# A change to a kernel

A Trainium2 kernel in raw Bass. Each change is traced through the code before it is run; then its result is given, and at the end why.

## The inputs

From the reference program:

~~~python
D_MODEL = 1024
BATCH = 1
SEQ = 1024
DEPTH = 2
GRID_W = 64
CTX_LEN = 256
HEAD_DIM = 64
GROUP_HEADS = 4
GROUP_WIDTH = GROUP_HEADS * HEAD_DIM
N_MIXERS = 4
MIX_WIDTH = N_MIXERS * GROUP_WIDTH
KV_HEADS = 2
KV_GROUPS = GROUP_HEADS // KV_HEADS
KV_WIDTH = KV_HEADS * HEAD_DIM
GDN_CONV = 3
GDN_CHUNK = 64
HGRN_CHUNK = 16
Q_BLOCK = 128
WINDOW = 128
ROPE_THETA = 10000.0
D_FF = 2816
FFN_CONV = 3
N_MOD = 6
EPS = 1e-6
NEG = -1e30
F32 = jnp.float32
IN_SIZES = (
    3 * GROUP_WIDTH,
    GROUP_WIDTH,
    2 * GROUP_HEADS,
    2 * GROUP_HEADS,
    GROUP_WIDTH,
    2 * KV_WIDTH,
    GROUP_WIDTH,
    2 * KV_WIDTH,
    GROUP_WIDTH,
    2 * GROUP_WIDTH,
    GROUP_WIDTH,
    GROUP_WIDTH,
)
IN_WIDTH = sum(IN_SIZES)
kernel_name = 'hybrid_parallel_heads_dit_block'
_drawn_inputs = setup_inputs
def setup_inputs(seed: int = 0) -> dict:
    key = jax.random.key(seed)
    ks = jax.random.split(key, 25)
    def normal(k, shape, scale):
        return jax.random.normal(k, shape, F32) * scale
    def gain(k, shape):
        return 1.0 + 0.05 * jax.random.normal(k, shape, F32)
    dt = jnp.exp(jax.random.uniform(ks[14], (DEPTH, 2, GROUP_HEADS), F32, math.log(1e-3), math.log(1e-1)))
    return {
        'x': normal(ks[0], (BATCH, SEQ, D_MODEL), 1.0),
        'c': normal(ks[1], (BATCH, D_MODEL), 1.0),
        'ctx': normal(ks[2], (BATCH, CTX_LEN, D_MODEL), 1.0),
        'c_ctx': normal(ks[3], (D_MODEL,), 1.0),
        'ada_w': normal(ks[4], (DEPTH, D_MODEL, N_MOD * D_MODEL), D_MODEL ** -0.5),
        'ada_b': normal(ks[5], (DEPTH, N_MOD * D_MODEL), 0.02),
        'norm_pre_mix': gain(ks[6], (DEPTH, D_MODEL)),
        'norm_post_mix': gain(ks[7], (DEPTH, D_MODEL)),
        'norm_pre_ffn': gain(ks[8], (DEPTH, D_MODEL)),
        'norm_post_ffn': gain(ks[9], (DEPTH, D_MODEL)),
        'w_in': normal(ks[10], (DEPTH, D_MODEL, IN_WIDTH), D_MODEL ** -0.5),
        'w_out': normal(ks[11], (DEPTH, MIX_WIDTH, D_MODEL), MIX_WIDTH ** -0.5),
        'gdn_conv_w': normal(ks[12], (DEPTH, GDN_CONV, 3 * GROUP_WIDTH), GDN_CONV ** -0.5),
        'gdn_a_log': jnp.log(jax.random.uniform(ks[13], (DEPTH, 2, GROUP_HEADS), F32, 1.0, 16.0)),
        'gdn_dt_bias': dt + jnp.log(-jnp.expm1(-dt)),
        'gdn_norm': gain(ks[15], (DEPTH, HEAD_DIM)),
        'attn_q_norm': gain(ks[16], (DEPTH, HEAD_DIM)),
        'attn_k_norm': gain(ks[17], (DEPTH, HEAD_DIM)),
        'swa_sink': normal(ks[18], (DEPTH, GROUP_HEADS), 0.5),
        'hgrn_lb_raw': normal(ks[19], (DEPTH, 2, GROUP_WIDTH), 0.5),
        'hgrn_norm': gain(ks[20], (DEPTH, HEAD_DIM)),
        'ffn_w_up': normal(ks[21], (DEPTH, D_MODEL, 2 * D_FF), D_MODEL ** -0.5),
        'ffn_conv_w': normal(ks[22], (DEPTH, FFN_CONV, 2 * D_FF), FFN_CONV ** -0.5),
        'ffn_conv_b': normal(ks[23], (DEPTH, 2 * D_FF), 0.02),
        'ffn_w_down': normal(ks[24], (DEPTH, D_FF, D_MODEL), D_FF ** -0.5),
    }
def setup_inputs(seed=0):
    import zlib
    import numpy as np
    out = dict(_drawn_inputs(seed))
    spreads = {}
    factors = {'gdn_norm': 2.953,
     'attn_q_norm': 8.0,
     'attn_k_norm': 8.0,
     'swa_sink': 59.076,
     'hgrn_lb_raw': 7.213,
     'hgrn_norm': 2.904,
     'ffn_conv_b': 4.096}
    for name, (base, spread) in spreads.items():
        noise = np.random.default_rng([zlib.crc32(name.encode()), seed]).standard_normal(out[name].shape)
        drawn = base * np.exp(spread * noise) if base else spread * noise
        out[name] = jnp.asarray(drawn.astype(out[name].dtype))
    for name, factor in factors.items():
        out[name] = (out[name] * factor).astype(out[name].dtype)
    return out
~~~

## The kernel

This version passes the check below. Parts that the changes do not touch are left out, as marked.

~~~python
from contextlib import ExitStack
import numpy as np
import concourse.bass as bass
from concourse import mybir
ALU = mybir.AluOpType
ACT = mybir.ActivationFunctionType
F32 = mybir.dt.float32
F32R = mybir.dt.float32r
U32 = mybir.dt.uint32
BF16 = mybir.dt.bfloat16
AX_X = mybir.AxisListType.X
P = 128
D_MODEL = 1024
SEQ = 1024
CTX = 256
T = SEQ + CTX
DEPTH = 2
HD = 64
H = 4
KD = D_MODEL // P
NT = T // P
# ... lines 22 to 29 left out
T_HF, T_HI, T_BK, T_BV, T_CK, T_CV, T_GK, T_GV, T_GQ, T_Z, T_BQ, T_CQ, T_HQ, T_HG, T_BETA = (
# ... lines 31 to 68 left out
C_SIN = C_COS + SEQ
NC = C_SIN + SEQ
N_BASE = C_EYE
N_MIX = C_BAND
SEGS = ((0, 512), (512, 512), (1024, 256))
def constants():
# ... lines 75 to 96 left out
    pos = np.arange(SEQ)
# ... lines 98 to 100 left out
    c[:, C_COS:C_COS + SEQ] = np.cos(ang.astype(np.float64))[:, pair].T
    c[:, C_SIN:C_SIN + SEQ] = np.sin(ang.astype(np.float64))[:, pair].T * np.where(i % 2, 1, -1)[:, None]
    return c
class Chip:
# ... lines 105 to 113 left out
    def sb(self, stack, name, shape, dt=F32, side=None):
        return stack.enter_context(self.nc.sbuf_tensor(f"{name}_{self.count}", shape, dt, side=side))
# ... lines 116 to 119 left out
    def banks(self, stack, name, n):
        return stack.enter_context(self.nc.psum_tensor(f"{name}_{self.count}", [P, n * 512], F32))
    def sem(self, stack, name):
        return stack.enter_context(self.nc.semaphore(f"{name}_{self.count}"))
    def sems(self, stack, name, n):
        return [self.sem(stack, f"{name}{i}") for i in range(n)]
    def mark(self, name):
        if name not in self.lent:
            if len(self.lent) == len(self.marks):
                self.marks.append(Mark(self.sem(self.whole, f"mark{len(self.marks)}")))
# ... lines 130 to 143 left out
        self.sem, self.base = sem, 0
    def at(self, n):
        return self.base + n
# ... lines 147 to 217 left out
def token_parts(n):
    return [(0, SEQ, 0)] + ([(SEQ, n, 1)] if n > SEQ else [])
# ... lines 220 to 226 left out
class Norm:
    def __init__(self, k, st, n, m_shift, m_scale, sq, acc, r, ps, spill=None, ada=None):
# ... lines 229 to 254 left out
    def scalar(self, act, between):
# ... lines 256 to 263 left out
        else:
# ... lines 265 to 277 left out
            for i, place in enumerate(self.ada_sums):
                ins = act.activation(self.ada_rows[:, i, :], place, ACT.Copy)
# ... lines 280 to 361 left out
        for lo, w in SEGS:
# ... lines 363 to 373 left out
    def ada_products(self, pe, first, last):
        if first == 0:
            pe.wait_ge(self.cond_done.sem, self.cond_done.at(1))
        for i in range(first, last):
            pe.wait_ge(self.ada_in[i].sem, self.ada_in[i].at(16))
            for c, place in enumerate(self.ada_sums):
                mm = pe.matmul(place, self.k.cond[:, i, :], self.ada_place(i)[:, c * 512:(c + 1) * 512],
# ... lines 381 to 394 left out
def input_projection_phase(k, a, layer):
    with k.phase() as st:
# ... lines 397 to 401 left out
        ps = [k.banks(st, f"ps{s}", 3) for s in range(2)]
# ... lines 403 to 408 left out
        n_own = SEQ if layer == DEPTH - 1 else T
# ... lines 410 to 417 left out
        if layer == 0:
            early = k.h[:, :, :].rearrange("p t n -> p (t n)").rearrange("p (i c) -> p i c", c=2 * D_MODEL)
            late = ada_w[:, :, :, :].rearrange("p s n c -> p s (n c)")
            extra = k.banks(st, "ada_sums", 2)
# ... lines 422 to 599 left out
def conv_parts(n):
    return [(0, SEQ)] + ([(SEQ, n)] if n > SEQ else [])
def gate_phase(k, o, oT_tile, z_tile, gain_col, n, ahead=None):
    with k.phase() as st:
# ... lines 604 to 607 left out
        ps = [k.banks(st, f"ps{s}", 3) for s in range(2)]
        z_in, sq_done, sum_done, ln_done, root_done, gain_done, gated_done, closed = (
            k.mark(m) for m in "z_in sq_done sum_done ln_done root_done gain_done gated_done closed".split())
        with k.nc.Block() as block:
# ... lines 612 to 629 left out
            def _(pe):
                for s in range(2):
                    pe.wait_ge(sq_done.sem, sq_done.at(s + 1))
                    for lo, w in SEGS[0:2 if n == SEQ else 3]:
# ... lines 634 to 651 left out
def chunk_of(d, i):
    return (i + NT - CTX // P) % NT if d == 0 else NT - 1 - i
def gdn_rows_phase(k, qkv, bg):
    with k.phase() as st:
        sq = k.sb(st, "sq", [P, 4, T])
        ps = [k.banks(st, f"ps{s}", 3) for s in range(2)]
# ... lines 658 to 746 left out
def gdn_mixer_phase(k, qkv, bg_rows, out, with_ctx):
    with k.phase() as st:
# ... lines 749 to 759 left out
        last = [bg_rows[:, 2 * P * d:2 * P * (d + 1)].rearrange("q (r a f) -> q r a f", r=2, a=2) for d in range(2)]
# ... lines 761 to 769 left out
        after = k.sb(st, "after", [P, 2, NT, H])
# ... lines 771 to 777 left out
        L = [k.banks(st, f"lv{d}", 2) for d in range(2)]
        KK = k.banks(st, "kk", 2)
        DT = k.banks(st, "dt", 1)
        O = k.banks(st, "o", 1)
        both = range(2)
# ... lines 783 to 820 left out
        def wants(c):
            return with_ctx or c < SEQ // P
# ... lines 823 to 846 left out
        with k.nc.Block() as block:
            @block.tensor
            def _(pe):
                def prologue():
# ... lines 851 to 854 left out
                    for n in range(batches):
                        place = ring[n % 5]
# ... lines 857 to 861 left out
                        if n < 5:
                            for e in range(4):
                                c, a = 2 * n + e // 2, e % 2
                                mm = pe.transpose(place[:, e * P:(e + 1) * P], qkv[:, 2 + a, c * P:(c + 1) * P],
                                                  k.const(C_IDENT))
                        else:
                            src = 4 if n < 10 else 2
                            for e in range(8):
                                c, r, a = 2 * (n % 5) + e // 4, e // 2 % 2, e % 2
                                for p in both:
                                    mm = pe.matmul(place[half[p], e * HD:(e + 1) * HD], qkv[half[p], src + a, toks(c, r)],
# ... lines 873 to 1051 left out
                def outputs_from_state(b, s):
# ... lines 1053 to 1057 left out
                    for d in both:
# ... lines 1059 to 1067 left out
                        for a in both:
                            for p in both:
                                at = 2 * P * d + P * a + HD * r
                                mm = pe.matmul(O[half[p], at:at + HD], state[half[p], d, a, :],
                                               qd[d][b % 2][half[p], a, HD * r:HD * (r + 1)],
                                               start=(fresh and a == 0), stop=False, skip_group_check=True)
                        mm.then_inc(o_begun[d].sem, 1)
                        fresh = False
                def outputs_from_chunk(b, s, d):
# ... lines 1077 to 1085 left out
                    for a in both:
                        for p in both:
                            at = 2 * P * d + P * a + HD * r
                            mm = pe.matmul(O[half[p], at:at + HD], vn[d][half[r], p, a, :],
                                           attn[d][b % 3][half[r], 2 * a + p, :], start=False, stop=True,
                                           skip_group_check=True)
# ... lines 1092 to 1152 left out
            def _(act):
                def prologue():
# ... lines 1155 to 1161 left out
                    for n in range(0, batches, 2):
                        act.wait_ge(turns_made.sem, turns_made.at(n + 1))
                        place = (ktok, vpar, kpar)[n // 5]
                        where = place[:, 2 * (n % 5):2 * (n % 5) + 2]
# ... lines 1166 to 1249 left out
            def _(dve):
                def prologue():
# ... lines 1252 to 1260 left out
                    for n in range(1, batches, 2):
                        dve.wait_ge(turns_made.sem, turns_made.at(n + 1))
                        place = (ktok, vpar, kpar)[n // 5]
                        where = place[:, 2 * (n % 5):2 * (n % 5) + 2]
# ... lines 1265 to 1277 left out
                def scores(f, d):
# ... lines 1279 to 1319 left out
                def new_state(b, s):
# ... lines 1321 to 1323 left out
                    for d in both:
                        r = order(d, s)
                        end = HD * r + (HD - 1 if d == 0 else 0)
                        dve.wait_ge(z_done[d].sem, z_done[d].at(2 * b + s + 1))
                        for a in both:
                            at = 512 * r + HD * a
                            ins = dve.scalar_tensor_tensor(state[:, d, a, :], state[:, d, a, :],
                                                           ecum[b % 2][:, d, a, end:end + 1], KK[:, at:at + HD],
                                                           ALU.mult, ALU.add)
                        ins.then_inc(state_done[d].sem, 1)
                def outputs(b):
# ... lines 1335 to 1339 left out
                    for d in both:
                        c = block_of(d, b)
                        place = out[:, :, c * P:(c + 1) * P]
                        dve.tensor_tensor(place, O[:, 2 * P * d:2 * P * (d + 1)].rearrange("q (a t) -> q a t", a=2), place,
                                          ALU.add).then_inc(o_added.sem, 1)
                prologue()
                for n in range(-1, steps + 3):
# ... lines 1347 to 1369 left out
                    scores(f, 0)
                    similarities(f, 1)
                    product_level(i, 4, 0)
                    scores(f, 1)
# ... lines 1374 to 1493 left out
def gdn_group(k, a, layer, with_ctx):
# ... lines 1495 to 1502 left out
    gate_phase(k, k.oT[:, 0:2, :], 0, T_Z, V_GNORM, T if with_ctx else SEQ, first_out_tile)
def hgrn_mixer_phase(k, o, with_ctx):
    with k.phase() as st:
# ... lines 1506 to 1519 left out
        pairs = [k.banks(st, f"pair{s}", 2) for s in range(3)]
        turned = [k.banks(st, f"turn{s}", 1) for s in range(2)]
        both = range(2)
        half = [slice(0, HD), slice(HD, P)]
        blocks = NT if with_ctx else SEQ // P
        n = blocks * P
        groups = [(0, 5), (5, blocks - 5)]
# ... lines 1527 to 1598 left out
        def widest_block(a, g, r, x):
# ... lines 1600 to 1602 left out
            keys = slice(HD * r + 32 * x, HD * r + 32 * x + 32)
            cols = slice(32 * (1 - x), 32 * (1 - x) + 32)
            return attn[keys, a, :, c0:c0 + w, cols], src[keys, :, :, cols]
        with k.nc.Block() as block:
# ... lines 1607 to 1618 left out
            def _(act):
# ... lines 1620 to 1624 left out
                def turns(first, place):
                    for g in range(3):
# ... lines 1627 to 1629 left out
                        act.activation(place[:, 4 * g:4 * g + w, :],
# ... lines 1631 to 1678 left out
            def _(dve):
# ... lines 1680 to 1704 left out
                def scale_queries(a, l, g):
                    first, last = 10 * g, min(10 * g + 10, 2 * blocks)
# ... lines 1707 to 1744 left out
                def output(a, g):
                    c0, w = groups[g]
                    dve.wait_ge(out_done.sem, out_done.at(2 * a + g + 1))
                    place = o[:, a, c0 * P:(c0 + w) * P].rearrange("q (c r m) -> q r c m", r=2, m=HD)
                    src = place_of("out", a, g)[:, :].rearrange("q (r y) -> q r y", r=2)[:, :, 0:w * HD]\
                        .rearrange("q r (c m) -> q r c m", m=HD)
                    dve.tensor_tensor(place, place, src, ALU.add).then_inc(out_added.sem, 1)
# ... lines 1752 to 1828 left out
            def _(pe):
# ... lines 1830 to 1834 left out
                def diagonal(a):
                    pe.wait_ge(diag_in.sem, diag_in.at(2 * a + 2))
                    for e, (lo, w) in enumerate(widths):
                        place = take_place("diag", a, e)
                        for at in range(0, w, 512):
                            m = min(512, w - at)
                            mm = pe.matmul(place[:, at:at + m], k.const(C_BLK), o[:, a, lo + at:lo + at + m],
                                           start=True, stop=True)
                        mm.then_inc(diag_done.sem, 1)
                def level(a, l):
                    for g, (c0, w) in enumerate(groups):
                        place = take_place("lv", a, l, g)
# ... lines 1847 to 1851 left out
                        for c in range(c0, c0 + w):
                            for r, p in ((0, 0), (1, 1), (1, 0), (0, 1)):
                                at = 512 * p + HD * (c - c0)
                                mm = pe.matmul(place[half[r], at:at + HD], faced_keys[half[p], c * P + HD * r:c * P + HD * (r + 1)],
# ... lines 1856 to 1868 left out
                def keys(a, d):
# ... lines 1870 to 1882 left out
                def within_chunks(a, g):
                    c0, w = groups[g]
                    place = take_place("out", a, g)
                    wait_read(pe, "lv", a, PAIRS - 2, 1)
                    wait_read(pe, "lv", a, PAIRS - 1, 1)
                    for c in range(c0, c0 + w):
                        for r in both:
                            for p in both:
                                at = 512 * r + HD * (c - c0)
                                mm = pe.matmul(place[half[p], at:at + HD], vt[half[r], a, c, half[p]],
                                               attn[half[r], a, p, c, :], start=(c == c0), stop=False,
                                               skip_group_check=True)
                    mm.then_inc(chunk_part.sem, 1)
                def from_states(a, g, d, last):
                    c0, w = groups[g]
                    place = place_of("out", a, g)
# ... lines 1899 to 1902 left out
                    for c in range(c0, c0 + w):
                        for r in both:
                            for p in both:
                                at = 512 * r + HD * (c - c0)
                                mm = pe.matmul(place[half[p], at:at + HD], states[a][half[p], d, when(d, c, r), :],
                                               queries_of(a, d)[half[p], 2 * c + r, :],
                                               start=False, stop=last, skip_group_check=True)
# ... lines 1910 to 1925 left out
                for d in both:
                    keys(0, d)
# ... lines 1928 to 1938 left out
                for d in both:
                    keys(1, d)
# ... lines 1941 to 1960 left out
def hgrn_group(k, with_ctx, ahead):
    with k.phase() as st:
        o = k.sb(st, "mixed_h", [P, 1, 2, T])
        hgrn_mixer_phase(k, o[:, 0], with_ctx)
        gate_phase(k, o[:, 0], 6, T_HG, V_HNORM, T if with_ctx else SEQ, ahead)
# ... lines 1966 to 1973 left out
class RowsAhead:
    def __init__(self, k, tiles, x, swapped, v):
        self.k, self.tiles, self.x, self.swapped, self.v = k, tiles, x, swapped, v
    def load(self, eng):
        k = self.k
        for j in range(3):
            rows = k.rows[self.tiles[j]]
            eng.dma_start(self.x[j], rows).then_inc(k.x_ahead[j].sem, 16)
            for e in range(2):
                eng.dma_start(self.swapped[j][e:P:2, 0:SEQ], rows[1 - e:P:2, 0:SEQ]).then_inc(k.swapped_ahead[j].sem, 16)
# ... lines 1984 to 1991 left out
def attention_rows_phase(k, rows, normed, extra, QA, QB, KA, KB, VO):
    with k.phase() as st:
        squares = k.sb(st, "squares", [P, 3, T]) if normed else None
        ps = [k.banks(st, f"ps{s}", 3) for s in range(2)]
# ... lines 1996 to 2002 left out
        cos, sin = k.table[:, 3 * P:3 * P + SEQ], k.table[:, 3 * P + SEQ:]
# ... lines 2004 to 2008 left out
        with k.nc.Block() as block:
            @block.sync
            def _(sp):
                if normed:
                    rows.load_values(sp)
                for g in range(2):
                    sp.wait_ge(hi_done.sem, hi_done.at(1 + g))
                    sp.dma_start(KB[own_rows[g], g, :].bitcast(F32), KA[own_rows[g], g, :].bitcast(F32)).then_inc(dup_in.sem, 16)
                for e in range(2):
                    for g in range(2):
                        sp.wait_ge(hi_done.sem, hi_done.at(3 + 2 * e + g))
                        sp.dma_start(QA[far_rows[g], 2 * g + e, :].bitcast(F32),
                                     QA[own_rows[g], 2 * g + e, :].bitcast(F32)).then_inc(dup_in.sem, 16)
                sp.wait_ge(dup_in.sem, dup_in.at(6 * 16))
            @block.scalar
            def _(act):
# ... lines 2025 to 2051 left out
                for g in range(2):
                    act.activation(KA[own_rows[g], g, :], x[0][own_rows[g], :], ACT.Copy).then_inc(hi_done.sem, 1)
                for e in range(2):
                    act.wait_ge(ready.sem, ready.at(2 + e))
                    for g in range(2):
                        act.activation(QA[own_rows[g], 2 * g + e, :], x[1 + e][own_rows[g], :], ACT.Copy)\
# ... lines 2058 to 2061 left out
            def _(dve):
                def partner(j):
                    dve.wait_ge(k.table_ahead.sem, k.table_ahead.at(16))
                    dve.wait_ge(k.swapped_ahead[j].sem, k.swapped_ahead[j].at(32))
                    if normed:
                        dve.scalar_tensor_tensor(swapped[j][:, 0:SEQ], swapped[j][:, 0:SEQ], k.vec(swapped_gains[j]), sin,
                                                 ALU.mult, ALU.mult).then_inc(sin_done.sem, 1)
                    else:
                        dve.tensor_tensor(swapped[j][:, 0:SEQ], swapped[j][:, 0:SEQ], sin, ALU.mult).then_inc(sin_done.sem, 1)
                def plain(j):
                    dve.wait_ge(k.x_ahead[j].sem, k.x_ahead[j].at(16))
                    dve.tensor_tensor(x[j][:, 0:SEQ], x[j][:, 0:SEQ], cos, ALU.mult).then_inc(cos_done.sem, 1)
                def itself(j):
                    dve.wait_ge(sq_done.sem, sq_done.at(j + 1))
                    dve.scalar_tensor_tensor(x[j][:, 0:SEQ], x[j][:, 0:SEQ], k.vec(gains[j]), cos, ALU.mult, ALU.mult)\
                        .then_inc(cos_done.sem, 1)
                    dve.tensor_scalar(x[j][:, SEQ:T], x[j][:, SEQ:T], k.vec(gains[j]), None, ALU.mult).then_inc(context_done.sem, 1)
                def together(j):
                    dve.wait_ge(sin_done.sem, sin_done.at(j + 1))
                    dve.wait_ge(cos_done.sem, cos_done.at(j + 1))
                    dve.tensor_tensor(x[j][:, 0:SEQ], x[j][:, 0:SEQ], swapped[j][:, 0:SEQ], ALU.add).then_inc(added.sem, 1)
# ... lines 2083 to 2087 left out
                def rest_of_keys():
                    for g in range(2):
                        dve.wait_ge(hi_done.sem, hi_done.at(g + 1))
                        dve.tensor_tensor(KA[far_rows[g], g, :], x[0][own_rows[g], :],
                                          KA[own_rows[g], g, :].bitcast(F32), ALU.subtract).then_inc(lo_dve.sem, 1)
                def rest_of_queries(e):
                    for g in range(2):
                        dve.wait_ge(hi_done.sem, hi_done.at(3 + 2 * e + g))
                        dve.tensor_tensor(QB[own_rows[g], 2 * g + e, :], x[1 + e][own_rows[g], :],
                                          QA[own_rows[g], 2 * g + e, :].bitcast(F32), ALU.subtract).then_inc(lo_dve.sem, 1)
# ... lines 2098 to 2122 left out
            def _(pool):
                def zero_queries(g):
                    return pool.memset(QB[far_rows[g], 2 * g:2 * g + 2, :].bitcast(F32), 0.0)
                if normed:
                    pool.memset(VO[:, :, :, HD:P], 1.0).then_inc(zero_done.sem, 1)
                    for g in range(2):
# ... lines 2129 to 2132 left out
                        pool.memset(KB[far_rows[g], g, :].bitcast(F32), 0.0).then_inc(zero_done.sem, 1)
                        pool.wait_ge(zero_done.sem, zero_done.at(4 * g + 3))
                        pool.memset(KB[one:one + 1, g, :].bitcast(F32), 1.0).then_inc(zero_done.sem, 1)
                        pool.wait_ge(zero_done.sem, zero_done.at(4 * g + 4))
                        pool.memset(KB[one + 32:one + 33, g, :].bitcast(F32), 1.0).then_inc(zero_done.sem, 1)
# ... lines 2138 to 2168 left out
class Queries:
    def __init__(self, g, heads, first, width, units, maxima):
        self.g, self.heads, self.first, self.width = g, heads, first, width
        self.units, self.maxima = units, maxima
def query_blocks(window, with_ctx):
    near_ctx = SEQ // P
    blocks = []
    for b in range(2):
        for h in range(H):
            q0 = 512 * b
            if not window:
                units = [[(j, h, q0, 512, 0, 0, ())] for j in (8, 9, 0, 1, 2, 3, 4, 5, 6, 7)]
                maxima = [(h, q0 + P * i, [(lo, n, lo) for lo, n in SEGS], (), 0, T) for i in range(4)]
            else:
                units = [[(near_ctx + j, h, q0, 512, 0, 0, ())] for j in range(2)]
                def piece(key, at):
                    lo, hi = max(key - 1, 4 * b), min(key + 1, 4 * b + 3)
                    bands = tuple((at + P * (c - lo), 2 if key < c else 1) for c in range(lo, hi + 1) if c != key)
                    return (key, h, P * lo, P * (hi + 1 - lo), at, P * (lo - 4 * b), bands)
                if b == 0:
                    units += [[piece(1, 0), piece(4, 384)], [piece(0, 0), piece(3, 256)], [piece(2, 0)]]
                else:
                    units += [[piece(6, 0), piece(3, 384)], [piece(7, 0), piece(4, 256)], [piece(5, 0)]]
# ... lines 2192 to 2205 stand in the diff
    with k.phase() as st:
        masks = k.sb(st, "masks", [P, 3, P], F32R)
        prob = k.sb(st, "prob", [P, 3, 512])
        negm = k.sb(st, "negm", [P, 3, 4])
        share = k.sb(st, "share", [HD, 2, 512])
# ... lines 2211 to 2218 stand in the diff
        masks_in, s1_done, max_done, neg_done, mrow_done, mhi_done, mlo_done, sink_done, s2_done, prob_done, \
            pv_done, den_done, share_done, out_done = (k.mark(n) for n in names)
        blocks = query_blocks(window, with_ctx)
        count = len(blocks)
# ... lines 2223 to 2234 stand in the diff
                here = []
            return here
        def rows_after(n, i):
            if n + 1 >= count:
                return False
            if window:
                return i == min(1, len(blocks[n].units) - 2)
            return i == (7 if n < 7 else 4 if n == 7 else 0)
        with k.nc.Block() as block:
            @block.sync
            def _(sp):
                if ahead is not None:
                    ahead.load(sp)
                    ahead.load_values(sp)
            @block.tensor
            def _(pe):
# ... lines 2251 to 2265 stand in the diff
                    g = blocks[n].g
                    pe.wait_ge(neg_done.sem, neg_done.at(n + 1))
                    if n:
                        pe.wait_ge(mlo_done.sem, mlo_done.at(n))
                    if n and window:
                        pe.wait_ge(sink_done.sem, sink_done.at(n))
                    for p in range(4):
                        mm = pe.matmul(mrow[far[g]:far[g] + HD, p * P:(p + 1) * P],
                                       negm[:, n % 3, p:p + 1].to_broadcast([P, HD]), k.const(C_IDENT),
                                       start=True, stop=True)
                    mm.then_inc(mrow_done.sem, 1)
                def products(n, i):
                    g, u = blocks[n].g, first_unit[n] + i
                    if i == 0:
                        pe.wait_ge(mlo_done.sem, mlo_done.at(n + 1))
                    if u >= 2:
                        pe.wait_ge(prob_done.sem, prob_done.at(u - 1))
                    for key, h, q, w, at, out, bands in blocks[n].units[i]:
                        cols = slice(key * P, (key + 1) * P)
                        pe.matmul(turned[u % 2][:, at:at + w], KA[:, g, cols], QA[:, h, q:q + w],
                                  start=True, stop=False)
                        mm = pe.matmul(turned[u % 2][:, at:at + w], KB[:, g, cols], QB[:, h, q:q + w],
                                       start=False, stop=True)
                        for b_at, which in bands:
                            mm = pe.matmul(turned[u % 2][:, b_at:b_at + P], masks[:, 0, :], masks[:, which, :],
                                           start=False, stop=True, skip_group_check=True)
                    mm.then_inc(s2_done.sem, 1)
                def values(n, i):
                    g, u = blocks[n].g, first_unit[n] + i
                    if i == 0 and n >= 2:
                        pe.wait_ge(out_done.sem, out_done.at(n - 1))
                    pe.wait_ge(prob_done.sem, prob_done.at(u + 1))
                    for e, (key, h, q, w, at, out, bands) in enumerate(blocks[n].units[i]):
                        mm = pe.matmul(outs[n % 2][:, out:out + w], VO[:, g, key, :], prob[:, u % 3, at:at + w],
                                       start=(i == 0 and e == 0), stop=(i == len(blocks[n].units) - 1),
                                       skip_group_check=True)
                    mm.then_inc(pv_done.sem, 1)
# ... lines 2303 to 2312 stand in the diff
                    for i in range(last + 1):
                        if i < last:
                            products(n, i + 1)
                        elif n + 1 < count:
                            products(n + 1, 0)
                        values(n, i)
                        for m, p in maxima_after(n, i):
                            maximum(m, p)
                        if rows_after(n, i):
                            max_rows(n + 1)
            @block.scalar
            def _(act):
                def exponential(n, i):
                    u = first_unit[n] + i
                    w = sum(piece[3] for piece in blocks[n].units[i])
# ... lines 2328 to 2332 left out
                def rows(n):
                    b = blocks[n]
                    o = far[b.g]
                    act.wait_ge(mrow_done.sem, mrow_done.at(n + 1))
                    place = QB[o:o + HD, b.heads[0]:b.heads[0] + len(b.heads), b.first:b.first + b.width]
                    act.activation(place, mrow[o:o + HD, 0:512].rearrange("p (a f) -> p a f", f=b.width), ACT.Copy)\
                        .then_inc(mhi_done.sem, 1)
                    if window:
                        if n >= 3:
                            act.wait_ge(den_done.sem, den_done.at(n - 2))
                        for e, h in enumerate(b.heads):
                            at = slice(e * b.width, (e + 1) * b.width)
                            ins = act.activation(sinks[HD:P, n % 3, at], mrow[o:o + HD, at], ACT.Exp,
                                                 scale=scale, bias=k.vecs[o:o + HD, V_SINK + h:V_SINK + h + 1])
                        ins.then_inc(sink_done.sem, 1)
                def inverse(n):
                    if window:
                        act.wait_ge(den_done.sem, den_done.at(n + 1))
                        sums = share[:, n % 2, :]
                    else:
# ... lines 2353 to 2355 left out
                        sums = outs[n % 2][HD:P, 0:512]
# ... lines 2357 to 2360 left out
                act.activation(masks[:, 0, :], k.const(C_IDENT), ACT.Copy)
                act.activation(masks[:, 1:3, :],
# ... lines 2363 to 2366 left out
                for n in range(count):
                    last = len(blocks[n].units) - 1
                    for i in range(last + 1):
                        if i < last:
                            exponential(n, i + 1)
                        elif n + 1 < count:
                            exponential(n + 1, 0)
                        if rows_after(n, i):
                            rows(n + 1)
                        if n and i == 0:
                            inverse(n - 1)
                inverse(count - 1)
            @block.vector
            def _(dve):
                def maximum(n, p):
                    lo, hi = blocks[n].maxima[p][4:6]
# ... lines 2383 to 2389 stand in the diff
                        heads = blocks[n].heads
                        if window:
                            for e, h in enumerate(heads):
                                part = negm[:, n % 3, 2 * e:2 * e + 4 // len(heads)]
                                last = dve.tensor_scalar(part, part, k.sink[:, h:h + 1], None, ALU.min)
                            last.then_inc(neg_done.sem, 1)
                        else:
                            dve.sem_inc(neg_done.sem, 1)
                def rows(n):
                    b = blocks[n]
                    o = far[b.g]
                    place = QB[o + 32:o + HD, b.heads[0]:b.heads[0] + len(b.heads), b.first:b.first + b.width]
                    dve.wait_ge(mhi_done.sem, mhi_done.at(n + 1))
                    if window:
                        dve.wait_ge(sink_done.sem, sink_done.at(n + 1))
                    dve.tensor_tensor(place, mrow[o + 32:o + HD, 0:512].rearrange("p (a f) -> p a f", f=b.width),
                                      place.bitcast(F32), ALU.subtract).then_inc(mlo_done.sem, 1)
                def denominator(n):
                    if window:
                        dve.wait_ge(pv_done.sem, pv_done.at(first_unit[n + 1]))
                        dve.wait_ge(sink_done.sem, sink_done.at(n + 1))
                        dve.tensor_tensor(share[:, n % 2, :], outs[n % 2][HD:P, 0:512], sinks[HD:P, n % 3, :],
                                          ALU.add).then_inc(den_done.sem, 1)
                def output(n):
                    b = blocks[n]
                    dve.wait_ge(share_done.sem, share_done.at(n + 1))
                    for e, h in enumerate(b.heads):
                        at = slice(e * b.width, (e + 1) * b.width)
                        ins = dve.tensor_tensor(
                            k.oT[HD * (h % 2):HD * (h % 2 + 1), oT_tile + b.g, b.first:b.first + b.width],
                            outs[n % 2][0:HD, at], share[:, n % 2, at], ALU.mult)
# ... lines 2421 to 2430 stand in the diff
                            maximum(m, p)
                        if rows_after(n, i):
                            rows(n + 1)
                        if n and i == 0:
                            denominator(n - 1)
                        if n and i == 1:
                            output(n - 1)
                denominator(count - 1)
                output(count - 1)
                dve.wait_ge(out_done.sem, out_done.at(count))
        for m in (mrow_done, mhi_done, mlo_done, neg_done, log_done, share_done, out_done):
            m.base += count
        for m in (s1_done, max_done):
# ... lines 2444 to 2446 left out
        if window:
# ... lines 2448 to 2455 left out
def attention_groups(k, a, with_ctx):
    with k.phase() as st:
        QA, QB = (k.sb(st, n, [P, H, T], F32R) for n in ("QA", "QB"))
        KA, KB = (k.sb(st, n, [P, 2, T], F32R) for n in ("KA", "KB"))
# ... lines 2460 to 2464 left out
        window = RowsAhead(k, (T_CK, T_CQ, T_CQ + 1, T_CV), [k.oT[:, t, :] for t in (0, 1, 4)],
                           [k.oT[:, 5, :], extra[:, 0, :], extra[:, 1, :]], extra[:, 2, :])
        attention_rows_phase(k, full, True, extra, QA, QB, KA, KB, VO)
        attention_phase(k, QA, QB, KA, KB, VO, 2, False, with_ctx, window)
        attention_rows_phase(k, window, False, extra, QA, QB, KA, KB, VO)
        attention_phase(k, QA, QB, KA, KB, VO, 4, True, with_ctx, DeltaQueriesAhead(k))
        k.table_ahead.base += 16
class Refresh:
    def __init__(self, k, segs, orders, m_gate, m_shift, m_scale, y, sq1, sq2, acc1, acc2, r1, r2, sums):
        self.k, self.segs, self.orders = k, segs, orders
# ... lines 2475 to 2483 left out
    def mod(self, m, s, t):
        c = 1 if self.segs[s][0] >= SEQ else 0
        return self.k.mods[:, m * KD + t, c:c + 1]
    def cols(self, s):
        lo, w = self.segs[s]
# ... lines 2489 to 2578 left out
        at = 256 * (s % 2)
# ... lines 2580 to 2627 left out
def segment_products(pe, place, w, rhs, cols, n_k, wait=None):
    for t in range(n_k):
        if wait is not None:
            wait(t)
        for i, (a, b) in enumerate(((0, 0), (1, 0), (0, 1))):
            mm = pe.matmul(place, w[a][:, t, :], rhs[b][:, t, cols],
                           start=(t == 0 and i == 0), stop=(t == n_k - 1 and i == 2))
    return mm
def mix_out_ffn_phase(k, a, layer, n):
    with k.phase() as st:
        hi_at = k.nc.sbuf_base - 4 * KD * T
        f = k.xT
        segs = [(0, 512), (512, 512), (1024, n - 1024)] if n > SEQ else [(0, 512)] + [(lo, 256) for lo in range(512, n, 256)]
        wide = segs[1][1] == 512
        last = len(segs) - 1
        tiles = range(KD)
        orders = [list(tiles) if s % 2 == 0 else list(reversed(tiles)) for s in range(last + 1)]
# ... lines 2645 to 2654 left out
        ps = [k.banks(st, f"ps{s}", 3) for s in range(2)]
        spare = k.banks(st, "spare", 2)
        sums = [spare[:, 0:512], spare[:, 512:1024]]
# ... lines 2658 to 2681 left out
        end = len(instances)
        loads, load_of, held, last_use = [], {}, {}, {}
        for i, (s, p, t) in enumerate(instances):
            if held.get(t % 4) != t:
                loads.append((t, last_use.get(t % 4)))
# ... lines 2687 to 2729 left out
        def close_layer(sp):
            for t in tiles:
                sp.dma_start(k.h[:, t, 0:n], k.x_dram[:, t, 0:n]).then_inc(x_back.sem, 16)
            if layer == DEPTH - 1:
                for t in tiles:
                    wait_closed(sp, t)
                    sp.dma_start(a["out"][:, t, :], k.xT[:, t, 0:SEQ]).then_inc(stored.sem, 16)
# ... lines 2737 to 2742 left out
        def sync_group(sp, j, first=False, last=False):
# ... lines 2744 to 2750 left out
        def tensor_first_up(pe):
            pe.wait_ge(evicted.sem, evicted.at(end))
# ... lines 2753 to 2777 left out
        def tensor_down(pe, parity, w=(wd_hi, wd_lo)):
# ... lines 2779 to 2783 left out
            for o in range(KD):
                s, cols = o % 2, slice(o * P, (o + 1) * P)
                weights, g = [x[:, :, cols] for x in w], (g_hi[:, parity], g_lo[:, parity])
                if o == 1:
                    pe.wait_ge(spare_free, 1)
                    pe.sem_inc(spare_free, -1)
                    for at in range(0, SEQ, 512):
                        mm = segment_products(pe, spare[:, at:at + 512], weights, g, slice(at, at + 512), FG)
                    if n > SEQ:
                        pe.wait_ge(ps_free[1], 1)
                        pe.sem_inc(ps_free[1], -1)
                        mm = segment_products(pe, ps[1][:, SEQ:n], weights, g, slice(SEQ, n), FG)
# ... lines 2796 to 2807 left out
        def round_down(act, hi=wd_hi, raw=wd_raw):
# ... lines 2809 to 2830 left out
        def scalar_group(act, j, parity, first=False, last=False):
# ... lines 2832 to 2871 left out
        def vector_down(dve, first=False, last_group=False):
# ... lines 2873 to 2882 left out
            for o in range(KD):
                s = o % 2
                if o == 1:
                    dve.wait_ge(spare_dve, 1)
                    dve.sem_inc(spare_dve, -1)
                    add(o, spare[:, :], 0, SEQ)
                    dve.sem_inc(spare_free, 1)
                    if n > SEQ:
                        add(o, ps[1][:, SEQ:n], SEQ, n)
# ... lines 2892 to 2947 left out
        def rest_down(pool, hi=wd_hi, raw=wd_raw, lo=wd_lo):
# ... lines 2949 to 2956 left out
        def pool_group(pool, parity, first=False, last=False):
# ... lines 2958 to 2981 left out
        with k.nc.Block() as block:
            @block.sync
            def _(sp):
# ... lines 2985 to 2996 left out
                sp.wait_ge(out_done.sem, out_done.at(end - 3))
# ... lines 2998 to 3000 left out
                sp.wait_ge(out_done.sem, out_done.at(end))
# ... lines 3002 to 3118 left out
            def _(dve):
# ... lines 3120 to 3162 left out
                dve.wait_ge(evicted.sem, evicted.at(end))
                dve.wait_ge(out_done.sem, out_done.at(end))
# ... lines 3165 to 3256 left out
        for m, count in ((w_hi_done, len(loads)), (w_lo_done, len(loads)), (o_hi_done, end), (o_lo_done, end),
                         (out_done, end), (evicted, end), (spilled, 16 * (last + 1))):
            m.base += count
def build(nc, a):
    k = Chip(nc)
    with ExitStack() as st:
# ... lines 3263 to 3283 left out
        for layer in range(DEPTH):
            with_ctx = layer < DEPTH - 1
            n = T if with_ctx else SEQ
# ... lines 3287 to 3306 left out
def layouts(x, c, ctx, c_ctx, ada_w, ada_b, norm_pre_mix, norm_post_mix, norm_pre_ffn, norm_post_ffn,
# ... lines 3308 to 3326 left out
    for l in range(DEPTH):
        w = w_in[l]
        qkv_z, beta, a, rest = w[:, :1024], w[:, 1024:1032], w[:, 1032:1040], w[:, 1040:].copy()
        for at in (0, 512):
            q = rest[:, at:at + 256].reshape(-1, H, HD)[:, heads]
            rest[:, at:at + 256] = q.reshape(-1, 256)
        last = np.zeros((D_MODEL, P), w.dtype)
        last[:, BETA_ROW:BETA_ROW + 8] = beta
        last[:, G_ROW:G_ROW + 8] = a
        ins.append(tiles(np.concatenate([qkv_z, rest, last], 1), KD)[list(TILE_ORDER)])
# ... lines 3337 to 3352 left out
        vecs.append(v)
# ... lines 3354 to 3359 left out
def kernel(**inputs):
# ... lines 3361 to 3366 left out
    aps["out"] = nc.dram_tensor("out_0_dram", (P, KD, SEQ), F32, kind="ExternalOutput").ap()
# ... lines 3368 to 3370 left out
    return got.transpose(1, 0, 2).reshape(D_MODEL, SEQ).T.reshape(1, SEQ, D_MODEL)
~~~

## The check

Each version is built for the chip and then run in the instruction-level simulator with its race detector on. The run must end, and the outputs must be finite and agree with the reference within bounds. A version can fail by a data race, a semaphore race, a deadlock, NaN or inf, wrong values, a read of memory that it has not written, or a refusal by the build. The simulator fills memory that was never written with NaN and refuses most reads of bytes that still belong to an earlier tile.

## Change 1, to the kernel above

~~~diff
--- before.py
+++ after.py
@@ -2192,14 +2192,16 @@
                 maxima = []
                 for c in range(4 * b, 4 * b + 4):
                     lo, hi = max(c - 1, 0), min(c + 1, 7)
-                    bands = (((512, 1),) if c > 0 else ()) + (((512 + P * (c + 1 - lo), 2),) if c < 7 else ())
-                    maxima.append((h, P * c, [(SEQ, CTX, 256), (P * lo, P * (hi + 1 - lo), 512)], bands,
-                                   256, 512 + P * (hi + 1 - lo)))
+                    w = P * (hi + 1 - lo)
+                    near, at_ctx, first, end = (1024, 768, 768, 1024 + w) if c % 2 else (512 - w, 512, 512 - w, 768)
+                    bands = (((near, 1),) if c > 0 else ()) + (((near + P * (c + 1 - lo), 2),) if c < 7 else ())
+                    maxima.append((h, P * c, [(SEQ, CTX, at_ctx), (P * lo, w, near)], bands, first, end))
             blocks.append(Queries(h // 2, [h], q0, 512, units, maxima))
     if with_ctx:
         for g in range(2):
             units = [[(near_ctx + j, 2 * g + x, SEQ, CTX, CTX * x, CTX * x, ()) for x in range(2)] for j in range(2)]
-            maxima = [(2 * g + x, SEQ + P * i, [(SEQ, CTX, 256)], (), 256, 512) for x in range(2) for i in range(2)]
+            maxima = [(2 * g + x, SEQ + P * i, [(SEQ, CTX, 512 + 256 * i)], (), 512 + 256 * i, 768 + 256 * i)
+                      for x in range(2) for i in range(2)]
             blocks.append(Queries(g, [2 * g, 2 * g + 1], SEQ, CTX, units, maxima))
     return blocks
 def attention_phase(k, QA, QB, KA, KB, VO, oT_tile, window, with_ctx, ahead=None):
@@ -2211,8 +2213,9 @@
         sinks = k.sb(st, "sinks", [P, 3, 512])
         scores = k.banks(st, "scores", 3)
         turned = [k.banks(st, f"turned{s}", 1) for s in range(2)]
-        outs = [k.banks(st, f"outs{s}", 1) for s in range(2)]
-        mrow = k.banks(st, "mrow", 1)
+        spare = k.banks(st, "outs", 3)
+        outs = [spare[:, 512 * s:512 * s + 512] for s in range(2)]
+        mrow = spare[:, 1024:1536]
         names = ("masks_in s1_done max_done neg_done mrow_done mhi_done mlo_done sink_done s2_done prob_done "
                  "pv_done den_done share_done out_done").split()
         log_done = k.mark("log_done")
@@ -2223,12 +2226,14 @@
         first_unit = [sum(len(b.units) for b in blocks[:n]) for n in range(count + 1)]
         scale = HD ** -0.5
         far = [HD * (1 - g) for g in range(2)]
+        def scores_of(n, p):
+            return spare if not window and n == 0 and p % 2 else scores
         def maxima_after(n, i):
             last = len(blocks[n].units) - 1
             if window:
                 here = [(n + 2, p) for p in range(4) if min(p, last) == i] if n + 2 < count else []
             elif n + 1 < 8:
-                here = [(n + 1, i // 2)] if i % 2 == 0 and i < 8 else []
+                here = [(n + 1, i // 2)] if i % 2 == 0 and (2 if n == 0 else 0) <= i < 8 else []
             elif n == 7 and with_ctx:
                 here = [(8, i)] if i < 4 else [(9, i - 5)] if 5 <= i < 9 else []
             else:
@@ -2251,15 +2256,19 @@
                 def maximum(n, p):
                     h, q, keys, bands, lo, hi = blocks[n].maxima[p]
                     g = blocks[n].g
-                    if 4 * n + p:
+                    place = scores_of(n, p)
+                    if window or n == 0:
+                        if 4 * n + p >= 2:
+                            pe.wait_ge(max_done.sem, max_done.at(4 * n + p - 1))
+                    else:
                         pe.wait_ge(max_done.sem, max_done.at(4 * n + p))
                     for first, w, at in keys:
-                        pe.matmul(scores[:, at:at + w], QA[:, h, q:q + P], KA[:, g, first:first + w],
+                        pe.matmul(place[:, at:at + w], QA[:, h, q:q + P], KA[:, g, first:first + w],
                                   start=True, stop=False)
-                        mm = pe.matmul(scores[:, at:at + w], QB[:, h, q:q + P], KB[:, g, first:first + w],
+                        mm = pe.matmul(place[:, at:at + w], QB[:, h, q:q + P], KB[:, g, first:first + w],
                                        start=False, stop=True)
                     for at, which in bands:
-                        mm = pe.matmul(scores[:, at:at + P], masks[:, 0, :], masks[:, which, :],
+                        mm = pe.matmul(place[:, at:at + P], masks[:, 0, :], masks[:, which, :],
                                        start=False, stop=True, skip_group_check=True)
                     mm.then_inc(s1_done.sem, 1)
                 def max_rows(n):
@@ -2303,10 +2312,12 @@
                 pe.wait_ge(masks_in.sem, masks_in.at(1))
                 for p in range(4):
                     maximum(0, p)
+                if window:
+                    for p in range(2):
+                        maximum(1, p)
                 max_rows(0)
-                if window:
-                    for p in range(4):
-                        maximum(1, p)
+                for p in range(2, 4) if window else range(1):
+                    maximum(1, p)
                 products(0, 0)
                 for n in range(count):
                     last = len(blocks[n].units) - 1
@@ -2383,7 +2394,7 @@
                     dve.wait_ge(s1_done.sem, s1_done.at(4 * n + p + 1))
                     if p == 0 and n >= 3:
                         dve.wait_ge(mrow_done.sem, mrow_done.at(n - 2))
-                    last = dve.tensor_reduce(negm[:, n % 3, p:p + 1], scores[:, lo:hi], AX_X, ALU.max, negate=True)
+                    last = dve.tensor_reduce(negm[:, n % 3, p:p + 1], scores_of(n, p)[:, lo:hi], AX_X, ALU.max, negate=True)
                     last.then_inc(max_done.sem, 1)
                     if p == 3:
                         dve.wait_ge(max_done.sem, max_done.at(4 * n + 4))
@@ -2421,10 +2432,12 @@
                     ins.then_inc(out_done.sem, 1)
                 for p in range(4):
                     maximum(0, p)
+                if window:
+                    for p in range(2):
+                        maximum(1, p)
                 rows(0)
-                if window:
-                    for p in range(4):
-                        maximum(1, p)
+                for p in range(2, 4) if window else range(1):
+                    maximum(1, p)
                 for n in range(count):
                     for i in range(len(blocks[n].units)):
                         for m, p in maxima_after(n, i):
~~~

### Trace

1. The diff, hunk by hunk.
 - `query_blocks`, window: odd `c` puts context scores at 768 and near scores at 1024; even `c` puts context at 512 and near at `512 - w`. The read range becomes `first..end`. Context blocks use 512 + 256·i.
 - Allocation: `outs0`, `outs1`, `mrow` (one bank each) become `spare` (3 banks) with slices.
 - `scores_of` returns `spare` for odd `p` of block 0 without a window. `maxima_after` drops i = 0 for n = 0.
 - PE `maximum`: the wait on `max_done` relaxes to `4n + p - 1`, and is skipped for the first two, when `window or n == 0`.
 - PE prologue: order of `maximum(1, p)` around `max_rows(0)`.
 - DVE `maximum` reads through `scores_of`.
 - DVE prologue: reordered to match.

2. Window layout in columns of `scores` (bank 0 = 0..511, bank 1 = 512..1023, bank 2 = 1024..1535).
 - c = 0: w = 256, near 256..511, context 512..767, read 256..767.
 - c = 1: w = 384, context 768..1023, near 1024..1407, read 768..1407.
 - c = 2: near 128..511, context 512..767, read 128..767.
 - c = 7: w = 256, near 1024..1279, read 768..1279.
 - Bands: for c = 1, (1024, 1) and 1024 + 128·2 = 1280, inside near. For c = 0, only 256 + 128 = 384. For c = 7, lo = 6 and only (1024, 1).
 - Every column read is written first by the keys loop, and no matmul crosses a bank. Values and written bytes are right.

3. Written-bits. Does a `start=True` clear bits that another open group needs? Context and near of one maximum sit in different banks: even in banks 1 and 0, odd in banks 1 and 2. The bands accumulate in the near bank, where nothing starts between the near scores and them. A later start in bank 1 comes after the earlier bank 1 group has stopped, and PE matmuls complete in order. Only bits are cleared, not data, so an even context half survives an odd start. This closes.

4. Space: before, 3 + 2·1 + 2·1 + 1 = 8 banks; after, 3 + 2 + 3 = 8. `mrow` is still a one-bank slice, and `mrow[o:o+HD, 0:512]` stays valid.

5. Without a window, n = 0. p = 0 writes `scores` with no wait, and p = 1 writes `spare` 0..1279 with no wait, in other banks. p = 2 waits max_done ≥ 1, so `scores` has been read. p = 3 waits ≥ 2, so `spare` has been read. While DVE reads one tensor, PE writes the other, and the banks are disjoint. `max_rows(0)` writes columns 1024.. of `spare` behind `pe.wait_ge(neg_done.sem, neg_done.at(n + 1))`, which follows all four maxima. `values(0, 0)` writes `outs[0]` later still, behind `prob_done` and the chain through `mlo_done`. Then `maximum(1, 0)` takes the else branch and waits max_done ≥ 4. The rest of block 1 runs at i = 2, 4, 6 (p = 1, 2, 3), so each runs once. This phase closes.

6. Deadlock in the window prologue. PE order is maxima 0..5, `max_rows(0)`, 6, 7. DVE order is maxima 0..5, `rows(0)`, 6, 7. Index 5 waits ≥ 4 and index 6 waits ≥ 5, both reached before DVE's `rows(0)`. `neg_done` for block 0 comes after index 3. `rows(0)` needs `mrow_done` and ACT's `rows`, neither of which needs a later maximum. In the loop, n + 2 with i = p gives the same order on both queues. Without a window, both run `maximum(1, 0)` after the row step. No cycle appears. `max_done` is incremented only by DVE reductions and the totals are unchanged; the left-out line for its base adjustment is not judged.

7. Window concurrency, first trips. Question: what orders PE's maximum index 1 against DVE's read of index 0? The PE line is `if 4 * n + p >= 2:`, so index 1 has no wait. Its first key tuple is `(SEQ, CTX, 768)`, so PE writes columns 768..1023, bank 1, all 128 partitions. DVE, released by s1_done ≥ 1, runs `dve.tensor_reduce(negm..., scores_of(n, p)[:, lo:hi]...)` over 256..767; columns 512..767 are bank 1 too, on all 128 partitions. The bytes are disjoint, but bank and quadrants are the same. PE goes straight on from index 0 to index 1, so the two are in flight together with no edge between them.

8. Middle trip: index 6 (block 1, p = 2, c = 2) waits max_done ≥ 5, which covers indices 0..4. Index 5 (c = 1) may still be reading 768..1407 while PE writes context at 512..767. Bank 1 is shared again. Last trip, context blocks with a window: p = 0 sits at 512..767 and p = 1 at 768..1023, both wholly in bank 1, again two in flight. The old wait `max_done.at(4 * n + p)` serialised every one of these.

9. Is disjointness by column enough? The Trainium skill's PSUM page says that TensorE writing and VectorE reading one bank in one quadrant at once raises PSUM_COLLISION, disjoint columns included, and that guarding must be by bank × quadrant, not by address. The kernel respects this elsewhere: DVE `rows` waits `sink_done` before reading `mrow`, although ACT's sink step only reads `mrow` and writes `sinks`, a wait that bytes alone do not call for. No other semaphore orders the pair in step 7: the `neg_done` and `mlo_done` waits stand after it in PE's queue.

10. The other users of PSUM (`turned`, `outs`, `mrow`) keep one bank each and their waits in the window phase, where `scores_of` never returns `spare`.

11. Weighing. Values, space, written-bits and queue order close. The remaining fault is PE writing half of bank 1 while DVE reads the other half, starting at the window phase's second maximum and recurring throughout. The forecast is a PSUM bank conflict. The doubt is whether the detector judges PSUM by bank or only by bytes; by bytes this version would pass.

Verdict before the run: it fails with a data race (chance of passing: 23 in 100).

### Result

The version failed with a data race.

~~~text
PsumBankConflict: PSUM bank conflict (core 0): DVE READ(scores_11) and the earlier PE WRITE(scores_11) both use PSUM bank 1, partitions 0-31, and nothing orders them: the earlier instruction is PE instruction #3487 and engine DVE is only synchronized with PE instructions through #3485.
Prior Instruction I-5172 :  PE Matmult out=[dt.float32@scores_11_set+768:[[1536, 128], [1, 256]]] in=[dt.float32r@KB_7_set+1024:[[2560, 128], [1, 256]], dt.float32r@QB_7_set+128:[[5120, 128], [1, 128]]] start_tensor_calc=False stop_tensor_calc=True tile_size=(128, 128) tile_position=(0, 0) 
Current Instruction I-6040 : DVE TensorReduce wait:S[mark2_3]>=74 out=[dt.float32@negm_11_set:[[12, 128], [1, 1]]] in=[dt.float32@scores_11_set+256:[[1536, 128], [1, 512]]] op=AluOpType.max axis=AxisListType.X negate=True  update:S[mark3_3]++1
~~~

## Trying a fix

Steps 7 and 8 found this: PE #3487 writes `scores_11` at 768, DVE reads 256..767, synchronized only through #3485. Bank 1 needs a full wait before its context write, with near scores going first. Context-only blocks can alternate banks 0 and 2, keeping the overlap.

~~~diff
--- before.py
+++ after.py
@@ -2196,10 +2196,10 @@
                     near, at_ctx, first, end = (1024, 768, 768, 1024 + w) if c % 2 else (512 - w, 512, 512 - w, 768)
                     bands = (((near, 1),) if c > 0 else ()) + (((near + P * (c + 1 - lo), 2),) if c < 7 else ())
-                    maxima.append((h, P * c, [(SEQ, CTX, at_ctx), (P * lo, w, near)], bands, first, end))
+                    maxima.append((h, P * c, [(P * lo, w, near), (SEQ, CTX, at_ctx)], bands, first, end))
             blocks.append(Queries(h // 2, [h], q0, 512, units, maxima))
     if with_ctx:
         for g in range(2):
             units = [[(near_ctx + j, 2 * g + x, SEQ, CTX, CTX * x, CTX * x, ()) for x in range(2)] for j in range(2)]
-            maxima = [(2 * g + x, SEQ + P * i, [(SEQ, CTX, 512 + 256 * i)], (), 512 + 256 * i, 768 + 256 * i)
+            maxima = [(2 * g + x, SEQ + P * i, [(SEQ, CTX, 256 + 768 * i)], (), 256 + 768 * i, 512 + 768 * i)
                       for x in range(2) for i in range(2)]
             blocks.append(Queries(g, [2 * g, 2 * g + 1], SEQ, CTX, units, maxima))
@@ -2264,4 +2264,6 @@
                         pe.wait_ge(max_done.sem, max_done.at(4 * n + p))
                     for first, w, at in keys:
+                        if window and 512 <= at < 1024 and n + p:
+                            pe.wait_ge(max_done.sem, max_done.at(4 * n + p))
                         pe.matmul(place[:, at:at + w], QA[:, h, q:q + P], KA[:, g, first:first + w],
                                   start=True, stop=False)
~~~

Near writes use bank 0 or 2 while DVE finishes the preceding maximum; bank 1 is written only after that reduction. Context blocks use 256..511 and 1024..1279, so adjacent indices never share a bank. Space, semaphore totals and the values are unchanged. Index 5 waits only for reduction 4, which precedes `rows(0)`, so the prologue gains no cycle. The remaining risk is a fault hidden in the reuse of `spare` or in the left-out lines, judged small. Chance of passing: 88 in 100.

The patched version passed the check.

The run confirms that the patched version builds, finishes without a race report and gives values within bounds; it was not run on a chip. The patch cures the fault. In blocks 0 to 7 of the window phase it gives up overlapping the context matmuls, and the band matmuls behind them, with the preceding reduction; the near matmuls may still overlap it. The bands write the near bank, so they could go before the context wait. No run tested the context-block hunk alone.

## Why change 1 failed

The deciding rule is in both the message and the Trainium skill's PSUM page: accesses by two engines to one bank in one partition quadrant must be ordered, even at disjoint columns. The first kernel was protected by `pe.wait_ge(max_done.sem, max_done.at(4 * n + p))`.

A chip could be harmed wherever the two accesses overlap in time: the page reports error 1004 and mostly wrong data for colliding readers, disjoint columns included.

The trace in hindsight. Step 7 decided it, and its column ranges and missing wait hold.

The result settles the doubt in step 11: the detector judges by bank, not by bytes. The recurrences in step 8 (index 6 against index 5, and the context blocks) follow from the code but were not reported by a run. The patched version has neither: a full wait precedes each context write to bank 1 after the first maximum, and the context blocks use banks 0 and 2. Step 6 left the base adjustment of `max_done` unjudged, on left-out lines.

To carry over. When a wait between two engines that access PSUM is relaxed to overlap two column ranges, convert both ranges to 512-column banks and require distinct banks, distinct 32-partition quadrants, or an ordering wait, for every pair that may be in flight.
